# A change to a kernel

A Trainium2 kernel in Tile for eight cores. Each change is traced through the code before it is run; then its result is given, and at the end why.

## The inputs

From the reference program:

~~~python
D_MODEL = 2048
BATCH = 1
SEQ = 512
DEPTH = 1
MIX_WIDTH = D_MODEL
CONV_CH = MIX_WIDTH // 2
CONV_GROUPS = 8
CONV_K = 31
GDN_HEAD_DIM = 128
GDN_V_HEADS = (MIX_WIDTH // 2) // GDN_HEAD_DIM
GDN_QK_HEADS = GDN_V_HEADS // 2
GDN_K_WIDTH = GDN_QK_HEADS * GDN_HEAD_DIM
GDN_V_WIDTH = GDN_V_HEADS * GDN_HEAD_DIM
SHORT_CONV_K = 4
CHUNK = 64
D_FF = ((8 * D_MODEL // 3 + 255) // 256) * 256
FFN_CONV_K = 3
EPS = 1e-6
IN_WIDTH = 2 * CONV_CH + 2 * GDN_K_WIDTH + 2 * GDN_V_WIDTH + 2 * GDN_V_HEADS
kernel_name = "hymba_style_conformer_conv_gated_deltanet_convffn"
_drawn_inputs = setup_float32
def setup_float32(seed: int = 0) -> dict:
    key = jax.random.key(0)
    ks = jax.random.split(key, 24)
    L = DEPTH
    def nrm(k, shape, scale):
        return jax.random.normal(k, shape, jnp.float32) * scale
    dt = jnp.exp(jax.random.uniform(ks[10], (L, GDN_V_HEADS), jnp.float32,
                                    np.log(1e-3).astype(np.float32), np.log(1e-1).astype(np.float32)))
    return {
        "x": nrm(ks[0], (BATCH, SEQ, D_MODEL), 1.0),
        "mix_norm_g": 1.0 + nrm(ks[1], (L, D_MODEL), 0.02),
        "w_in": nrm(ks[2], (L, D_MODEL, IN_WIDTH), D_MODEL ** -0.5),
        "conv_dw_w": nrm(ks[3], (L, CONV_K, CONV_CH), CONV_K ** -0.5),
        "conv_dw_b": nrm(ks[4], (L, CONV_CH), 0.02),
        "conv_ln_g": 1.0 + nrm(ks[5], (L, CONV_CH), 0.02),
        "conv_ln_b": nrm(ks[6], (L, CONV_CH), 0.02),
        "conv_pw_w": nrm(ks[7], (L, CONV_CH, CONV_CH), CONV_CH ** -0.5),
        "conv_pw_b": nrm(ks[8], (L, CONV_CH), 0.02),
        "gdn_conv_w": nrm(ks[9], (L, SHORT_CONV_K, 2 * GDN_K_WIDTH + GDN_V_WIDTH), SHORT_CONV_K ** -0.5),
        "gdn_a_log": jnp.log(jax.random.uniform(ks[11], (L, GDN_V_HEADS), jnp.float32, 1.0, 16.0)),
        "gdn_dt_bias": dt + jnp.log(-jnp.expm1(-dt)),
        "gdn_norm_g": 1.0 + nrm(ks[12], (L, GDN_HEAD_DIM), 0.02),
        "w_out": nrm(ks[13], (L, MIX_WIDTH, D_MODEL), MIX_WIDTH ** -0.5),
        "ffn_norm_g": 1.0 + nrm(ks[14], (L, D_MODEL), 0.02),
        "w_up": nrm(ks[15], (L, D_MODEL, 2 * D_FF), D_MODEL ** -0.5),
        "ffn_conv_w": nrm(ks[16], (L, FFN_CONV_K, D_FF), FFN_CONV_K ** -0.5),
        "ffn_conv_b": nrm(ks[17], (L, D_FF), 0.02),
        "w_down": nrm(ks[18], (L, D_FF, D_MODEL), D_FF ** -0.5),
        "final_norm_g": 1.0 + nrm(ks[19], (D_MODEL,), 0.02),
    }
def setup_float32(seed=0):
    import zlib
    import numpy as np
    out = dict(_drawn_inputs(seed))
    spreads = {}
    factors = {'mix_norm_g': 3.407,
     'conv_dw_b': 19.443,
     'conv_ln_g': 44.416,
     'conv_ln_b': 52.816,
     'conv_pw_b': 35.264,
     'gdn_norm_g': 7.378,
     'ffn_norm_g': 11.71,
     'ffn_conv_b': 16.857,
     'final_norm_g': 8.491}
    for name, (base, spread) in spreads.items():
        noise = np.random.default_rng([zlib.crc32(name.encode()), seed]).standard_normal(out[name].shape)
        drawn = base * np.exp(spread * noise) if base else spread * noise
        out[name] = __import__('jax').numpy.asarray(drawn.astype(out[name].dtype))
    for name, factor in factors.items():
        out[name] = (out[name] * factor).astype(out[name].dtype)
    return out
def setup_inputs():
    return {k: jnp.asarray(v).astype(jnp.bfloat16) for k, v in setup_float32(0).items()}
~~~

## The kernel

This version passes the check below. Parts that the changes do not touch are left out, as marked.

~~~python
from concourse import mybir
import concourse.bass as bass
BF = mybir.dt.bfloat16
F32 = mybir.dt.float32
I32 = mybir.dt.int32
ALU = mybir.AluOpType
ACTF = mybir.ActivationFunctionType
GRP = [list(range(8))]
EPS = 1e-6
AX8 = ("core_a", "core_b", "hbm")
def input_shard_spec():
    return {
        "ffn_norm_g": (None, AX8),
        "conv_dw_w": (None, None, AX8),
        "conv_dw_b": (None, AX8),
        "conv_ln_g": (None, AX8),
        "conv_ln_b": (None, AX8),
        "conv_pw_w": (None, None, AX8),
        "conv_pw_b": (None, AX8),
        "w_out": (None, None, AX8),
        "ffn_conv_w": (None, None, AX8),
        "ffn_conv_b": (None, AX8),
        "w_down": (None, AX8, None),
    }
def kernel(tc, ins, outs):
    nc = tc.nc
    out = outs[0]
    PE, DVE, ACT, POOL, SP = nc.tensor, nc.vector, nc.scalar, nc.gpsimd, nc.sync
    with tc.sbuf_pool(name="keep", bufs=1) as kp, tc.psum_pool(name="ps", bufs=1) as pp:
        mix_cm = tc.sbuf_pool(name="mix", bufs=1)
        mp = mix_cm.__enter__()
        def T(shape, dt=BF, name=None, pool=None, tag=None, bufs=None):
            kw = {}
            if tag is not None:
                kw["tag"] = tag
            if bufs is not None:
                kw["bufs"] = bufs
            return (pool or mp).tile(shape, dt, name=name, **kw)
        def PS(shape, dt=F32, name=None, tag="ps", bufs=4):
            return pp.tile(shape, dt, name=name, tag=tag, bufs=bufs)
        def sync_dep(inst, on, why):
            tc.add_manual_dep(inst.ins, on.ins.name, mybir.DependencyInfo(mybir.DependencyClass.Sync, mybir.DependencyReason.DATA),
                              reason=why)
# ... lines 44 to 59 left out
        def xs(t, c):
            return x2[c // 2][:, t, c % 2, :]
        def ld_w(dst, off, rows=slice(0, 2048)):
            return SP.dma_start(out=dst, in_=win[rows, off].rearrange("(k p) c -> p k c", p=128))
        def rsqrt(dst, src, scale):
            n = dst.shape[0]
            ACT.activation(dst, src, ACTF.Ln, scale=scale, bias=epst[0:n])
            ACT.activation(dst, dst, ACTF.Exp, scale=-0.5)
        xg = T([128, 16, 512], name="xg")
        class Proj:
            def __init__(self, w, s, nm, tk=slice(0, 512)):
                self.w, self.s, self.nm, self.tk, self.p = w, s, nm, tk, None
            def go(self, k0, k1):
                if self.p is None:
                    self.p = PS([128, self.tk.stop - self.tk.start], name=f"pj{self.nm}", tag="acc")
                for k in range(k0, k1):
                    PE.matmul(self.p[:], self.w[:, k, self.s, :], xg[:, k, self.tk], start=(k == 0), stop=(k == 15))
# ... lines 77 to 137 left out
            def lm(ls):
                for l in ls:
                    DVE.tensor_scalar(tmpm[:, l % 4, :], yl[:], float(1 << l), -1.0, ALU.is_ge, ALU.mult)
                for l in ls:
                    DVE.scalar_tensor_tensor(lmask[:, l, :], yl[:], float(2 << l), tmpm[:, l % 4, :], ALU.is_lt, ALU.mult)
            def squares(c, ts=(0, 1, 2, 3)):
                for t in ts:
                    if t % 2 == 0 or (t, c) == (3, 3):
                        junk = T([128, 512], name=f"junk{c}{t}", tag="SQ", bufs=2)
                        DVE.scalar_tensor_tensor(junk[:], xs(t, c), 1.0, xs(t, c), ALU.mult, ALU.mult, accum_out=ss[:, t, c:c + 1])
                    else:
                        junk = T([128, 512], name=f"junk{c}{t}", tag="SG", bufs=2)
                        ACT.activation(junk[:], xs(t, c), ACTF.Square, accum_out=ss[:, t, c:c + 1])
# ... lines 151 to 155 left out
            def row_rstd():
                DVE.tensor_reduce(sst[:], ss[:], mybir.AxisListType.X, ALU.add)
                rsqrt(rst[:], sst[:], 1.0 / 2048)
                for c in range(4):
                    DVE.tensor_scalar(dgt[:, c, :], identf[:], rst[:, c:c + 1], None, ALU.mult)
            def row_bcast():
                for c in range(4):
                    PE.matmul(psr[:, c * 128:(c + 1) * 128], onesf[:], dgt[:, c, :], start=True, stop=True)
# ... lines 164 to 252 left out
        wo = [T([128, 8, 256], name=f"wo{i}", pool=kp, tag=f"xgh1{i}") for i in range(2)]
        def load_wo():
            for i in range(2):
                SP.dma_start(out=wo[1 - i][:], in_=ins["w_out"][0, 1024 - 1024 * i:2048 - 1024 * i, :].rearrange(
                    "(k p) c -> p k c", p=128))
        ENG = {mybir.EngineType.PE, mybir.EngineType.Activation, mybir.EngineType.DVE}
        man = tc.manual_schedule(engines=ENG)
        man.__enter__()
        def clampy(src, nm, n=512):
            y = T([128, n], name=f"y{nm}", tag="YC", bufs=2)
            DVE.tensor_scalar(y[:], src, -43.0, None, ALU.max)
            return y
        def sig1(y, nm, n=512):
            e = T([128, n], F32, name=f"e{nm}", tag="f32", bufs=5)
            ACT.activation(e[:], y[:], ACTF.Exp, scale=-1.0)
            return e
        def sig2(e):
            ACT.activation(e[:], e[:], ACTF.Ln, bias=1.0)
        def sig3(e, nm, n=512):
            g = T([128, n], name=f"g{nm}", tag="SG", bufs=2)
            ACT.activation(g[:], e[:], ACTF.Exp, scale=-1.0)
            return g
        def sigm(y, nm, n=512):
            e = sig1(y, nm, n)
            sig2(e)
            return sig3(e, nm, n)
        def scaled(i, nm):
            buf = T([128, 515], name=f"cb{nm}")
            DVE.memset(buf[:, 0:3], 0.0)
            return buf, [lambda h=h: DVE.tensor_tensor(
                buf[:, 3 + 256 * h:259 + 256 * h], kq8[h][:, bass.ds(hpv * 2 + i, 1), :].rearrange("p o f -> p (o f)"),
                rsb[:, 256 * h:256 * h + 256], ALU.mult) for h in range(2)]
        def scaled_ps(psrc, nm):
            buf = T([128, 515], name=f"cb{nm}")
            DVE.memset(buf[:, 0:3], 0.0)
            DVE.tensor_tensor(buf[:, 3:515], psrc[:], rsb[:], ALU.mult)
            return buf
        def short_conv(buf, d0, nm, t0=0, n=512):
            pc = PS([128, n], name=f"pc{nm}")
            for j in range(4):
                PE.matmul(pc[:], dgs[:, d0 + j, :], buf[:, t0 + j:t0 + j + n], start=(j == 0), stop=(j == 3))
            return pc
        pv = Proj(wvz, 0, "v")
        pz = [Proj(wvz, 1, f"z{h}", slice(256 * h, 256 * h + 256)) for h in range(2)]
        row_bcast()
        for h in range(2):
# ... lines 299 to 375 left out
        V = {}
        def ag_in():
            V["ag"] = T([128, 512], name="ag", tag="A2")
            DVE.tensor_tensor(V["ag"][:], pg.p[:], rsb[:], ALU.mult)
            V["yag"] = clampy(V["ag"][:], "a")
        def facs():
            fac = T([128, 4, 4], F32, name="fac")
            DVE.tensor_copy(fac[:, 0, :], lnb[:])
            DVE.tensor_copy(fac[:, 3, :], pgr[:, :, 127])
            DVE.tensor_tensor(fac[:, 1, :], lnb[:], gc[:], ALU.add)
            DVE.tensor_tensor(fac[:, 2, :], fac[:, 3, :], gc[:], ALU.subtract)
            V["ef"] = T([128, 4, 4], F32, name="ef")
            ACT.activation(V["ef"][:], fac[:], ACTF.Exp)
            V["dmn"] = T([128, 4, 128], F32, name="dmn", tag="dmn")
            DVE.tensor_scalar(V["dmn"][:], dif[:], 0.0, None, ALU.min)
        def eg_():
            V["eg"] = T([128, 4, 128], name="eg")
            ACT.activation(V["eg"][:], pgr[:], ACTF.Exp)
# ... lines 394 to 400 left out
        def level_mask(l, h):
            cs = slice(2 * h, 2 * h + 2)
            (DVE if l < 3 else POOL).tensor_tensor(nl[:, l, cs], lb[:, cs], lmask[:, l, :].unsqueeze(1).to_broadcast([128, 2, 128]), ALU.mult)
# ... lines 404 to 426 left out
        def later(fn, cost=0.0):
            fill.append((cost, fn))
        def F(us):
            while fill and us > 0:
                cost, fn = fill.pop(0)
                fn()
                us -= cost
            while fill and fill[0][0] == 0.0:
                fill.pop(0)[1]()
        def mm(pj, k0, k1):
            for k in range(k0, k1):
                later(lambda k=k: pj.go(k, k + 1), 0.263 * (pj.tk.stop - pj.tk.start) / 512)
        def sig_steps(key, y, n=512):
            def a():
                V["e" + key] = sig1(y(), key, n)
            def b():
                sig2(V["e" + key])
            def c():
                V["g" + key] = sig3(V["e" + key], key, n)
            return a, b, c
        def ub_in():
            av = T([128, 512], name="av", tag="A1")
            DVE.tensor_tensor(av[:], pa.p[:], rsb[:], ALU.mult)
            ub = T([128, 542], name="ub")
            DVE.memset(ub[:, 0:30], 0.0)
            DVE.tensor_tensor(ub[:, 30:542], V["ga"][:], av[:], ALU.mult)
            V["ub"] = ub
        def dT_():
            V["dT"] = T([128, 4, 128], name="dT")
            ACT.activation(V["dT"][:], V["dmn"][:], ACTF.Exp)
            DVE.tensor_tensor(V["dT"][:], V["dT"][:], minc[:].unsqueeze(1).to_broadcast([128, 4, 128]), ALU.mult)
        def dgs_v():
            for i in range(8, 12):
                DVE.tensor_scalar(dgs[:, i, :], identb[:], prmA[:, i:i + 1], None, ALU.mult)
        prm = T([128, 5], F32, name="prm")
        cb = T([128, 1], F32, name="cb")
        def col(i):
            return prm[:, i:i + 1]
        def conv_par():
            pstb = PS([128, 5], BF, name="pstb")
            PE.transpose(pstb[:], prmb[:], identb[0:5, 0:5])
            DVE.tensor_copy(prm[:], pstb[:])
            dwb = T([128, 1], name="dwb")
            DVE.tensor_copy(dwb[:], pstb[:, 0:1])
            V["dwb"] = dwb
        def conv_par2():
            dwb = V["dwb"]
            pcb = PS([128, 1], name="pcb")
            PE.matmul(pcb[:], cmat[:], dwb[:], start=True, stop=True)
            DVE.tensor_copy(cb[:], pcb[:])
        pus = {}
        def conv_mm(h, j):
            if j == 0:
                pus[h] = PS([128, 256], name=f"pu{h}", tag="acc")
            PE.matmul(pus[h][:], dgw[:, j, :], V["ub"][:, j + 256 * h:j + 256 * h + 256], start=(j == 0), stop=(j == 30))
        def gather(dst, src, stream, pat="R p f -> S p R f"):
            with tc.collective(replica_groups=GRP, shared_outs=[dst], sems=1, stream=stream) as cc:
                inc = cc.remote_dma_broadcast_einops(dst, src, remote_sem=cc.sems[0], repeat=pat)
                cc.wait_inc(cc.sems[0], inc, acquire=[dst])
# ... lines 486 to 488 left out
        def tail(h):
            W = {}
            def s1():
                W["sq"] = T([128, 256], name=f"sqc{h}", tag="SQ", bufs=2)
                ACT.activation(W["sq"][:], pus[h][:], ACTF.Square, bias=cb[:])
            def s2():
                pvr = PS([128, 256], name=f"pvr{h}")
                PE.matmul(pvr[:], onesm[:], W["sq"][:], start=True, stop=True)
                W["rl"] = T([128, 256], F32, name=f"rl{h}", tag="f32", bufs=5)
                rsqrt(W["rl"][:], pvr[:], 1.0)
            def s3(mid=None):
                un = T([128, 256], F32, name=f"un{h}", tag="f32", bufs=5)
                DVE.scalar_tensor_tensor(un[:], pus[h][:], cb[:], W["rl"][:], ALU.add, ALU.mult)
                if mid:
                    mid()
                DVE.tensor_scalar(un[:], un[:], col(1), col(2), ALU.mult, ALU.add)
                W["un"] = un
                W["y"] = clampy(un[:], f"u{h}", 256)
            def s4(*mids):
                e = sig1(W["y"], f"u{h}", 256)
                if mids:
                    mids[0]()
                sig2(e)
                if mids:
                    mids[1]()
                W["g"] = sig3(e, f"u{h}", 256)
            def s5():
                um = T([128, 256], name=f"umine{h}")
                DVE.tensor_tensor(um[:], W["un"][:], W["g"][:], ALU.mult)
                gather(uall[:, :, h * 256:(h + 1) * 256], um[:], f"u{h}")
            return s1, s2, s3, s4, s5
        pps = {}
        def pointwise(h, k0=0, k1=8):
            tk = slice(h * 256, (h + 1) * 256)
            if k0 == 0:
                pps[h] = PS([128, 256], name=f"pp{h}", tag="acc")
            pp_ = pps[h]
            for k in range(k0, k1):
                PE.matmul(pp_[:], wpw[:, k, :], uall[:, k, tk], start=(k == 0), stop=(k == 7))
            if k1 < 8:
                return
            am = T([128, 256], name=f"amine{h}")
            ACT.activation(am[:], pp_[:], ACTF.Identity, bias=col(3))
            gather(aall[:, :, tk], am[:], f"a{h}")
        def kt():
            pkt = PS([128, 4, 128], BF, name="pkt")
            for c in range(4):
                PE.transpose(pkt[:, c, :], kn[:, c, :], identb[:])
            kT = T([128, 4, 128], name="kT", tag="YC", bufs=2)
            ACT.copy(kT[:], pkt[:])
            V["kbg"] = T([128, 4, 128], name="kbg")
            V["kd"] = T([128, 4, 128], name="kd")
            for nm, i in (("kbg", 1), ("kd", 2)):
                POOL.tensor_tensor(V[nm][:], kT[:], V["ef"][:, i, :].unsqueeze(2).to_broadcast([128, 4, 128]), ALU.mult)
        def v1():
            V["vb0"] = scaled_ps(pv.p, "v")
        def v4():
            pvt = PS([128, 4, 128], BF, name="pvt")
            for c in range(4):
                PE.transpose(pvt[:, c, :], V["vs"][:, c * 128:(c + 1) * 128], identb[:])
            V["vb"] = T([128, 4, 128], name="vb")
            for c in range(4):
                DVE.tensor_scalar(V["vb"][:, c, :], pvt[:, c, :], V["ef"][:, 0, c:c + 1], None, ALU.mult)
        def conv_steps(key, buf, d0):
            def one(j):
                if j == 0:
                    V["pc" + key] = PS([128, 512], name=f"pc{key}")
                PE.matmul(V["pc" + key][:], dgs[:, d0 + j, :], buf()[:, j:j + 512], start=(j == 0), stop=(j == 3))
                if j == 3:
                    V["y" + key] = clampy(V["pc" + key][:], key)
            return [(lambda j=j: one(j), 0.263) for j in range(4)]
        def v3():
            V["vs"] = T([128, 512], name="sv")
            DVE.tensor_tensor(V["vs"][:], V["pcv"][:], V["gv"][:], ALU.mult)
        def q3():
            V["qs"] = T([128, 512], name="sq")
            DVE.tensor_tensor(V["qs"][:], V["pcq"][:], V["gq"][:], ALU.mult)
            V["sqq"] = T([128, 512], name="sqq", tag="SQ", bufs=2)
            DVE.tensor_tensor(V["sqq"][:], V["qs"][:], V["qs"][:], ALU.mult)
        def q4():
            pn = PS([128, 512], name="pnq")
            PE.matmul(pn[:], onesb[:, 0:128], V["sqq"][:], start=True, stop=True)
            r = T([128, 512], F32, name="rq", tag="f32", bufs=5)
            rsqrt(r[:], pn[:], 1.0)
            V["qn"] = T([128, 4, 128], name="qn")
            DVE.scalar_tensor_tensor(V["qn"][:].rearrange("p c f -> p (c f)"), V["qs"][:], 128.0 ** -0.5, r[:], ALU.mult, ALU.mult)
        def q5():
            pqk = PS([128, 4, 128], name="pqk")
            for c in range(4):
                PE.matmul(pqk[:, c, :], kn[:, c, :], V["qn"][:, c, :], start=True, stop=True)
            V["pqk"] = pqk
            V["qk"] = T([128, 4, 128], name="qk")
            V["qg"] = T([128, 4, 128], name="qg")
            POOL.tensor_tensor(V["qg"][:], V["qn"][:], V["eg"][:], ALU.mult)
        zs = T([128, 512], name="zs")
        def z1(h):
            tk = slice(h * 256, h * 256 + 256)
            V[f"zz{h}"] = T([128, 256], name=f"zz{h}", tag=f"A{2 - h}")
            DVE.tensor_tensor(V[f"zz{h}"][:], pz[h].p[:], rsb[:, tk], ALU.mult)
            V[f"yz{h}"] = clampy(V[f"zz{h}"][:], f"z{h}", 256)
        z3 = [sig_steps(f"z{h}", lambda h=h: V[f"yz{h}"], 256) for h in range(2)]
        def z2(h):
            DVE.tensor_tensor(zs[:, h * 256:h * 256 + 256], V[f"zz{h}"][:], V[f"gz{h}"][:], ALU.mult)
        t0, t1 = tail(0), tail(1)
        def cm(h, j0, j1):
            for j in range(j0, j1):
                later(lambda j=j: conv_mm(h, j), 0.131)
        prf = T([128, 26], F32, name="prf", pool=kp)
        gfin = T([128, 256], name="gfin", pool=kp)
        selb = T([128, 2, 32], name="selb", pool=kp)
        bsum = T([128, 128], F32, name="bsum", pool=kp)
        def ffn_par():
            pst3 = PS([128, 26], BF, name="pst3")
            PE.transpose(pst3[:], prm3[:], identb[0:26, 0:26])
            DVE.tensor_copy(prf[:], pst3[:])
        def ffn_sel():
            selq = T([128, 128], name="selq")
            xm = T([128, 128], I32, name="xm", tag="YC", bufs=2)
            DVE.tensor_scalar(xm[:], ii[:], 112, None, ALU.bitwise_and)
            DVE.scalar_tensor_tensor(selq[:], jj[:], 16.0, xm[:], ALU.mult, ALU.is_equal)
            V["selq"] = selq
        def tail_sel():
            xm2 = T([128, 128], I32, name="xm2", tag="YC", bufs=2)
            DVE.tensor_scalar(xm2[:], xo[:], 15, None, ALU.bitwise_and)
            DVE.tensor_scalar(bsum[:], xm2[:], 0.0, None, ALU.is_equal)
            xm3 = T([128, 32], I32, name="xm3")
            DVE.tensor_scalar(xm3[:], jj[:, 0:32], 15, None, ALU.bitwise_and)
            for q in range(2):
                DVE.scalar_tensor_tensor(selb[:, q, :], ii[:, 0:32], -16.0 * q, xm3[:], ALU.add, ALU.is_equal)
        def ffn_par2():
            selq = V["selq"]
            pgf = PS([128, 256], name="pgf")
            PE.matmul(pgf[:], selq[0:8, :], g8[:], start=True, stop=True)
            ACT.copy(gfin[:], pgf[:])
        x1g, ssr, xres, p1s, xbs = [], [], [], {}, []
        def wo_1(h, m, k0, k1):
            tk = slice(h * 256, (h + 1) * 256)
            w, src = (wo[1], oall) if h == 0 else (wo[0], aall)
            if k0 < 0:
                p1s[h, m] = PS([128, 256], name=f"p1{h}{m}", tag="acc")
                for t in range(2):
                    PE.matmul(p1s[h, m][:, t * 128:(t + 1) * 128], xr[:, 2 * h + t, m * 128:(m + 1) * 128], identb[:],
                              start=(t == 0), stop=False, skip_group_check=True)
            for k in range(max(k0, 0), k1):
                PE.matmul(p1s[h, m][:], w[:, k, m * 128:(m + 1) * 128], src[:, k, tk], start=False, stop=False,
                          skip_group_check=True)
        def send(dst, src, stream, pat):
            with tc.collective(replica_groups=GRP, shared_outs=[dst], sems=1, stream=stream) as cc:
                inc = cc.remote_dma_broadcast_einops(dst, src, remote_sem=cc.sems[0], repeat=pat)
                cc.wait_inc(cc.sems[0], inc, acquire=[dst])
        def wo_2(h):
            tk = slice(h * 256, (h + 1) * 256)
            w, src = (wo[0], aall) if h == 0 else (wo[1], oall)
            xb = T([128, 2, 256], name=f"xb{h}", pool=kp)
            xgm = T([128, 2, 256], name=f"xgm{h}", pool=kp)
            sqx = T([128, 2, 256], name=f"sqx{h}", tag="SQ", bufs=2)
            xgh = [T([128, 8, 256], name=f"xgh{h}{m}", pool=kp, tag=f"xgh{h}{m}") for m in range(2)]
            ssm = T([1, 256], F32, name=f"ssm{h}", pool=kp)
            ssh = T([8, 256], F32, name=f"ssh{h}", pool=kp)
            pss = PS([1, 256], name=f"pss{h}")
            xbs.append(xb)
            x1g.append(xgh)
            ssr.append(ssh)
            for m in range(2):
                p1 = p1s[h, m]
                for k in range(8):
                    PE.matmul(p1[:], w[:, k, m * 128:(m + 1) * 128], src[:, k, tk], start=False,
                              stop=(k == 7), skip_group_check=True)
                if m == 0:
                    DVE.tensor_scalar(xgm[:, m, :], p1[:], prf[:, m:m + 1], None, ALU.mult)
                else:
                    ACT.activation(xgm[:, m, :], p1[:], ACTF.Copy, scale=prf[:, m:m + 1])
                send(xgh[m][:], xgm[:, m, :], f"x{h}{m}", "R p t -> S p R t")
            for m in range(2):
                ACT.activation(sqx[:, m, :], p1s[h, m][:], ACTF.Square)
                V["gate"] = DVE.tensor_copy(xb[:, m, :], p1s[h, m][:])
            def rest():
                for m in range(2):
                    PE.matmul(pss[:], onesb[:, 0:1], sqx[:, m, :], start=(m == 0), stop=(m == 1))
                DVE.tensor_copy(ssm[:], pss[:])
                send(ssh[:], ssm[:], f"x{h}0", "R p t -> S (R p) t")
            return rest
        pgus = {}
        def up_mm(h, m, halves=(0, 1)):
            def xk(k):
                return x1g[h][k % 2][:, k // 2, :]
            ks = list(range(0, 16, 2)) + list(range(1, 16, 2))
            if m < 5:
                if (h, m) not in pgus:
                    pgus[h, m] = PS([128, 2, 256], name=f"pgu{h}{m}", tag="acc")
                pgu = pgus[h, m]
                for half in halves:
                    for s in range(2):
                        for k in ks[8 * half:8 * half + 8]:
                            PE.matmul(pgu[:, s, :], wup[:, k, s, m * 128:m * 128 + 128], xk(k),
                                      start=(s == 0 and k == 0), stop=(k == 15), skip_group_check=True)
            else:
                pgu = PS([128, 256], name=f"pgu{h}{m}", tag="acc")
                for k in ks:
                    PE.matmul(pgu[:], wupt[:, k].rearrange("p s f -> p (s f)"), xk(k), start=(k == 0), stop=(k == 15))
            pgus[(h, m)] = pgu
        def put(*items):
            for it in items:
                if callable(it):
                    later(it)
                elif callable(it[0]):
                    later(*it)
                elif it[0] is conv_in:
                    cm(*it[1:])
                else:
                    mm(*it)
        conv_in = object()
        a3, q3s, v3s = (sig_steps("a", lambda: V["yag"]), sig_steps("q", lambda: V["yq"]), sig_steps("v", lambda: V["yv"]))
        CV = conv_in
        put((pv, 8, 14), (pv, 14, 16), v1, a3[0], dgs_v, (conv_par, 0.1), a3[1],
            lambda: lm((4, 5, 6)), (conv_par2, 0.05), a3[2], *conv_steps("q", lambda: qb, 4), q3s[0], q3s[1], *conv_steps("v", lambda: V["vb0"], 8), v3s[0],
            (pa, 10, 12), q3s[2], (pa, 12, 16), v3s[1], ub_in, q3, v3s[2], (kt, 0.27), (pz[0], 0, 8), v3, (q4, 0.27), (pz[0], 8, 12), (CV, 0, 0, 8), dT_,
            (v4, 0.27), (CV, 0, 8, 31), (pz[0], 12, 16), t0[0], load_wo, (CV, 1, 0, 2), t0[1], (CV, 1, 2, 6), t0[2], lambda: z1(0), (CV, 1, 6, 8), ffn_sel)
        for l in range(1, 7):
            m2, tn2, tt2 = [], [], []
            for h in range(2):
                pm = PS([128, 2, 128], name=f"pm{l}{h}")
                for c in range(2):
                    PE.matmul(pm[:, c, :], nl[:, l, 2 * h + c, :], tt[h][:, c, :], start=True, stop=True)
                m = T([128, 2, 128], name=f"m2{l}{h}", tag=f"m2{h}", bufs=2)
                ACT.copy(m[:], pm[:])
                m2.append(m)
            if l < 6:
                for h in range(2):
                    level_mask(l + 1, h)
            F(0.8)
            for h in range(2):
                p = PS([128, 2, 128], name=f"pt{l}{h}")
                for c in range(2):
                    PE.matmul(p[:, c, :], tn[h][:, c, :], m2[h][:, c, :], start=True, stop=(h == 0))
                    if h == 1:
                        PE.matmul(p[:, c, :], identb[:], tt[h][:, c, :], start=False, stop=True)
                t_ = T([128, 2, 128], name=f"tt{l}{h}", tag=f"tt{h}", bufs=2)
                if h == 0:
                    DVE.tensor_tensor(t_[:], p[:], tt[h][:], ALU.add)
                else:
                    ACT.copy(t_[:], p[:])
                tt2.append(t_)
                if l < 6:
                    p = PS([128, 2, 128], name=f"pq{l}{h}")
                    for c in range(2):
                        PE.matmul(p[:, c, :], m2[h][:, c, :], tn[h][:, c, :], start=True, stop=True)
                    t_ = T([128, 2, 128], name=f"tn{l}{h}", tag=f"tn{h}", bufs=2)
                    DVE.tensor_tensor(t_[:], p[:], tn[h][:], ALU.add)
                    tn2.append(t_)
            F(0.6)
            tt = tt2
            tn = tn2
        def tts(c):
            return tt[c // 2][:, c % 2, :]
        while "vb" not in V or "qn" not in V:
            F(0.1)
        F(1.25)
        man2 = tc.manual_schedule(engines=ENG)
        man2.__enter__()
        ef, kbg, kd, vb = (V[n] for n in ("ef", "kbg", "kd", "vb"))
        def conv1(j0, j1):
            for j in range(j0, j1):
                conv_mm(1, j)
        pw_ = PS([128, 4, 128], name="pw_")
        for c in range(1, 3):
            PE.matmul(pw_[:, c, :], tts(c), kbg[:, c, :], start=True, stop=True)
        pwT = PS([128, 4, 128], name="pwT")
        for c in range(1, 4):
            PE.matmul(pwT[:, c, :], kbg[:, c, :], tts(c), start=True, stop=True)
        pu2 = PS([128, 4, 128], name="pu2")
        uu = T([128, 4, 128], name="uu")
        for c in range(3):
            PE.matmul(pu2[:, c, :], tts(c), vb[:, c, :], start=True, stop=True)
        wt = T([128, 4, 128], name="wt")
        ACT.copy(wt[:, 1:3], pw_[:, 1:3])
        ACT.copy(uu[:, 0:3], pu2[:, 0:3])
        q5()
        qk, qg = V["qk"], V["qg"]
        DVE.tensor_tensor(qk[:], V["pqk"][:], V["dT"][:], ALU.mult)
        F(0.4)
        pA = PS([128, 3, 128], name="pA", tag="acc")
        for c in range(1, 3):
            PE.matmul(pA[:, c, :], wt[:, c, :], kd[:, c, :], start=True, stop=True)
        nwT = T([128, 4, 128], name="nwT")
        ACT.activation(nwT[:, 1:4], pwT[:, 1:4], ACTF.Copy, scale=-1.0)
        aT = T([128, 3, 128], name="aT")
        for c in range(1, 3):
            DVE.scalar_tensor_tensor(aT[:, c, :], identf[:], ef[:, 3, c:c + 1], pA[:, c, :], ALU.mult, ALU.subtract)
        F(0.5)
        st = T([128, 4, 128], name="st")
        pvn = [PS([128, 2, 128], name=f"pvn{h}") for h in range(2)]
        po = [PS([128, 2, 128], name=f"po{h}") for h in range(2)]
        vn = [T([128, 2, 128], name=f"vn{h}") for h in range(2)]
        def vnew(c):
            PE.matmul(pvn[c // 2][:, c % 2, :], tts(c), vb[:, c, :], start=True, stop=(c == 0))
            if c > 0:
                PE.matmul(pvn[c // 2][:, c % 2, :], nwT[:, c, :], st[:, c, :], start=False, stop=True)
        def outp(c):
            PE.matmul(po[c // 2][:, c % 2, :], vn[c // 2][:, c % 2, :], qk[:, c, :], start=True, stop=(c == 0))
            if c > 0:
                PE.matmul(po[c // 2][:, c % 2, :], st[:, c, :], qg[:, c, :], start=False, stop=True)
        O = [{}, {}]
        def nrm_a(h):
            O[h]["sq"] = T([128, 256], name=f"osq{h}", tag="SQ", bufs=2)
            ACT.activation(O[h]["sq"][:], po[h][:].rearrange("p c f -> p (c f)"), ACTF.Square)
        def nrm_b(h):
            O[h]["pos"] = PS([128, 256], name=f"pos{h}")
            PE.matmul(O[h]["pos"][:], onesm[:], O[h]["sq"][:], start=True, stop=True)
        def nrm_c1(h):
            O[h]["ro"] = T([128, 256], F32, name=f"ro{h}", tag="f32", bufs=5)
            ACT.activation(O[h]["ro"][:], O[h]["pos"][:], ACTF.Ln, bias=epst[:])
        def nrm_c2(h):
            ACT.activation(O[h]["ro"][:], O[h]["ro"][:], ACTF.Exp, scale=-0.5)
        def nrm_c(h):
            nrm_c1(h)
            nrm_c2(h)
        def nrm_d(h):
            tk = slice(h * 256, (h + 1) * 256)
            rz = T([128, 256], F32, name=f"rz{h}", tag="f32", bufs=5)
            DVE.scalar_tensor_tensor(rz[:], O[h]["ro"][:], col(4), zs[:, tk], ALU.mult, ALU.mult)
            om = T([128, 256], name=f"omine{h}")
            DVE.tensor_tensor(om[:], po[h][:].rearrange("p c f -> p (c f)"), rz[:], ALU.mult)
            gather(oall[:, :, tk], om[:], f"o{h}")
        def state(c):
            pS = PS([128, 128], name=f"pS{c}")
            PE.matmul(pS[:], kd[:, c, :], uu[:, c, :], start=True, stop=(c == 0))
            if c > 0:
                PE.matmul(pS[:], aT[:, c, :], st[:, c, :], start=False, stop=True)
            DVE.tensor_copy(st[:, c + 1, :], pS[:])
        state(0)
        vnew(0)
        F(0.5)
        state(1)
        vnew(1)
        ACT.copy(vn[0][:], pvn[0][:])
        F(0.4)
        state(2)
        outp(0)
        outp(1)
        nrm_a(0)
        F(1000.0)
        z3[0][0]()
        t0[3](z3[0][1], lambda: None)
        t0[4]()
        z3[0][2]()
        z2(0)
        conv1(8, 12)
        pz[1].go(0, 4)
        conv1(12, 18)
        nrm_b(0)
        conv1(18, 22)
        vnew(2)
        vnew(3)
        nrm_c1(0)
        nrm_c2(0)
        ACT.copy(vn[1][:], pvn[1][:])
        nrm_d(0)
        conv1(22, 31)
        t1[0]()
        pz[1].go(4, 8)
        pointwise(0)
        t1[1]()
        ffn_par()
        wo_1(0, 0, -1, 0)
        outp(2)
        outp(3)
        nrm_a(1)
        ffn_par2()
        wo_1(0, 1, -1, 0)
        nrm_b(1)
        nrm_c(1)
        t1[2]()
        t1[3]()
        t1[4]()
        wo_1(0, 0, 0, 8)
        wo_1(0, 1, 0, 8)
        rest0 = wo_2(0)
        pz[1].go(8, 16)
        z1(1)
        for f in z3[1]:
            f()
        pointwise(1)
        rest0()
        z2(1)
        nrm_d(1)
        tail_sel()
        up_mm(0, 0)
        wo_1(1, 0, -1, 8)
        wo_1(1, 1, -1, 8)
        wo_2(1)()
        man2.__exit__(None, None, None)
        mix_cm.__exit__(None, None, None)
        late_cm = tc.sbuf_pool(name="late", bufs=1, reuse_waits="tile")
        lp = late_cm.__enter__()
        act = T([128, 6, 512], name="act", pool=lp)
        gus = [T([128, 2, 514], name=f"gu{m}", pool=lp) for m in range(6)]
        for m in range(6):
            DVE.memset(gus[m][:, 0, 0:2], 0.0)
        DVE.memset(act[64:128, 5, :], 0.0)
        rs2 = []
        def rstd2(h):
            pr2 = PS([128, 256], name=f"pr2{h}")
            PE.matmul(pr2[:], onesf[0:8, :], ssr[h][:], start=True, stop=True)
            r2 = T([128, 256], F32, name=f"r2{h}", pool=lp)
            rsqrt(r2[:], pr2[:], 1.0 / 2048)
            rs2.append(r2)
        def up(h, m):
            if (h, m) not in pgus:
                up_mm(h, m)
            up_a(h, m)
            up_b(h, m)
        acts = {}
        def up_a(h, m):
            M = 128 if m < 5 else 64
            gu = gus[m]
            o = h * 256
            pgu = pgus[(h, m)]
            if m == 0:
                rstd2(h)
            if m < 5:
                DVE.tensor_tensor(gu[:, :, 2 + o:258 + o], pgu[:], rs2[h][:].unsqueeze(1).to_broadcast([128, 2, 256]), ALU.mult)
            else:
                for s in range(2):
                    ps_ = slice(64 * s, 64 * s + 64)
                    DVE.tensor_tensor(gu[0:64, s, 2 + o:258 + o], pgu[ps_, :], rs2[h][ps_, :], ALU.mult)
            if m < 5:
                ws = [prf[0:M, 2 + 5 * w + m:3 + 5 * w + m] for w in range(3)]
                bb = prf[0:M, 17 + m:18 + m]
            else:
                ws = [prf[0:M, 22 + w:23 + w] for w in range(3)]
                bb = prf[0:M, 25:26]
            c1 = T([128, 256], name=f"c1{h}{m}", pool=lp, tag="c1", bufs=2)
            c2 = T([128, 256], name=f"c2{h}{m}", pool=lp, tag="c2", bufs=2)
            DVE.tensor_scalar(c1[0:M], gu[0:M, 0, o:o + 256], ws[0], bb, ALU.mult, ALU.add)
            DVE.scalar_tensor_tensor(c2[0:M], gu[0:M, 0, o + 1:o + 257], ws[1], c1[0:M], ALU.mult, ALU.add)
            c3 = T([128, 256], name=f"c3{h}{m}", pool=lp, tag="c3", bufs=2)
            DVE.scalar_tensor_tensor(c3[0:M], gu[0:M, 0, o + 2:o + 258], ws[2], c2[0:M], ALU.mult, ALU.add)
            e = T([128, 256], F32, name=f"fe{h}{m}", pool=lp, tag="fe", bufs=2)
            c5 = T([128, 256], name=f"c5{h}{m}", pool=lp, tag="c5", bufs=2)
            DVE.tensor_scalar(c5[0:M], c3[0:M], -43.0, None, ALU.max)
            ACT.activation(e[0:M], c5[0:M], ACTF.Exp, scale=-1.0)
            ACT.activation(e[0:M], e[0:M], ACTF.Ln, bias=1.0)
            sl = T([128, 256], name=f"sl{h}{m}", pool=lp, tag="sl", bufs=2)
            ACT.activation(sl[0:M], e[0:M], ACTF.Exp, scale=-1.0)
            c4 = T([128, 256], name=f"c4{h}{m}", pool=lp, tag="c4", bufs=2)
            DVE.tensor_tensor(c4[0:M], c3[0:M], gu[0:M, 1, 2 + o:258 + o], ALU.mult)
            acts[h, m] = sl, c4
        def up_b(h, m):
            M = 128 if m < 5 else 64
            sl, c4 = acts[h, m]
            DVE.tensor_tensor(act[0:M, m, h * 256:h * 256 + 256], sl[0:M], c4[0:M], ALU.mult)
        parts, rows, O2 = {}, {}, {}
        pds = {}
        def down_mm(t, ccs=range(4), ks=range(6)):
            if t not in parts:
                parts[t] = T([128, 2048], name=f"part{t}", pool=lp, tag="part", bufs=2)
            part = parts[t]
            for cc4 in ccs:
                cs = slice(cc4 * 512, (cc4 + 1) * 512)
                if t == 3 and cc4 == 3:
                    for i in range(2):
                        c0 = 1536 + 256 * i
                        pd = PS([128, 256], name=f"pd3{3 + i}", tag="acc")
                        for k in range(6):
                            PE.matmul(pd[:], act[:, k, 384:512], wdn[:, k, c0:c0 + 256], start=(k == 0), stop=(k == 5))
                        (DVE.tensor_copy if i == 0 else ACT.copy)(part[:, c0:c0 + 256], pd[:])
                    continue
                if 0 in ks:
                    pds[t, cc4] = PS([128, 512], name=f"pd{t}{cc4}", tag="acc")
                pd = pds[t, cc4]
                for k in ks:
                    PE.matmul(pd[:], act[:, k, t * 128:(t + 1) * 128], wdn[:, k, cs], start=(k == 0), stop=(k == 5))
                if 5 not in ks:
                    continue
                if cc4 < 3:
                    ACT.copy(part[:, cs], pd[:]) if cc4 % 2 == 0 else DVE.tensor_copy(part[:, cs], pd[:])
                else:
                    ACT.copy(part[:, 1536:1792], pd[:, 0:256])
                    DVE.tensor_copy(part[:, 1792:2048], pd[:, 256:512])
        def down(t):
            down_mm(t)
            reduce_rows(t)
        def reduce_rows(t):
            part = parts[t]
            red = T([128, 256], name=f"red{t}", pool=lp)
            with tc.collective(replica_groups=GRP, shared_outs=[red[:]], shared_ins=[part[:]], sems=1, stream=f"s{t}") as cc:
                inc = cc.remote_dma_broadcast_einops(red[:], part[:], remote_sem=cc.sems[0],
                                                     reduce="R (S j) (q f) -> S (q j) f", sizes=dict(q=8), op=ALU.add)
                cc.wait_inc(cc.sems[0], inc, acquire=[red[:]], acquire_for_writing=[part[:]])
            rows[t] = red
        def swap(t, q0, q1):
            tile = T([16 * q1, 8, 256] if q0 == 0 else [128, q1 - q0, 256], name=f"r8{t}{q0}", pool=lp)
            dst = tile[:]
            src = parts[t][:, 256 * q0:256 * q1]
            with tc.collective(replica_groups=GRP, shared_outs=[dst], sems=1, stream=f"s{t}{q0}") as cc:
                inc = cc.remote_dma_broadcast_einops(dst, src, remote_sem=cc.sems[0],
                                                     rearrange="R (S j) (q f) -> S (q j) R f" if q0 == 0 else
                                                     "R (S j) (q f) -> S (R j) q f", sizes=dict(q=q1 - q0))
                cc.wait_inc(cc.sems[0], inc, acquire=[dst])
            rows.setdefault(t, []).append(tile)
        def fin_a(t):
            sy = T([128, 1], F32, name=f"sy{t}", pool=lp, tag="sy", bufs=2)
            jk = T([128, 256], name=f"jk{t}", pool=lp, tag="jk", bufs=2)
            if t < 3:
                y = T([128, 256], F32, name=f"y{t}", pool=lp, tag="y", bufs=2)
                DVE.tensor_tensor(y[:], rows[t][:], xres[t // 2][:, t % 2, :], ALU.add)
            else:
                y = PS([128, 256], name=f"y{t}", tag="acc")
                PE.matmul(y[:], identb[:], xres[t // 2][:, t % 2, :], start=True, stop=False, skip_group_check=True)
                for r_ in range(8):
                    PE.matmul(y[0:96, :], identb[0:96, 0:96], rows[t][0][:, r_, :], start=False, stop=(r_ == 7), skip_group_check=True)
                for q in range(2):
                    PE.matmul(y[96:128, :], selb[:, q, :], rows[t][1][:, q, :], start=False, stop=(q == 1), skip_group_check=True)
            if t == 3:
                V["fo3"] = T([128, 256], name="fo3", pool=lp)
                DVE.tensor_tensor(V["fo3"][:], y[:], gfin[:], ALU.mult)
            ACT.activation(jk[:], y[:], ACTF.Square, accum_out=sy[:])
            O2[t] = [y, sy]
        def fin_b(t):
            pf = PS([128, 1], name=f"pf{t}")
            PE.matmul(pf[:], bsum[:], O2[t][1][:], start=True, stop=True)
            rf = T([128, 1], F32, name=f"rf{t}", pool=lp, tag="rf", bufs=2)
            rsqrt(rf[:], pf[:], 1.0 / 2048)
            yg = T([128, 256], F32, name=f"yg{t}", pool=lp, tag="yg", bufs=2)
            DVE.tensor_tensor(yg[:], O2[t][0][:], gfin[:], ALU.mult)
            O2[t] = yg, rf
        held = []
        def fin_c(t):
            yg, rf = O2[t]
            fo = T([128, 256], name=f"fo{t}", pool=lp)
            V["fo"] = DVE.tensor_scalar(fo[:], yg[:], rf[:], None, ALU.mult)
            ev = T([128, 2048], name=f"ev{t}", pool=lp)
            n = 8 if t < 3 else 4
            for q in range(0, 8, n):
                dst = ev[:, 256 * q:256 * (q + n)]
                with tc.collective(replica_groups=GRP, shared_outs=[dst], sems=1, stream=f"f{t}{q}") as cc:
                    inc = cc.remote_dma_broadcast_einops(dst, fo[16 * q:16 * (q + n), :], remote_sem=cc.sems[0],
                                                         repeat="R (q j) f -> S (R j) (q f)", sizes=dict(q=n))
                    cc.wait_inc(cc.sems[0], inc, acquire=[dst])
                held.append((out[0, t * 128:(t + 1) * 128, 256 * q:256 * (q + n)], dst))
            while held and t != 2:
                o_, i_ = held.pop(0)
                SP.dma_start(out=o_, in_=i_)
        def fin_last():
            t = 3
            fin_a(t)
            y, sy = O2[t]
            fo = V["fo3"]
            ev = T([128, 2048], name=f"ev{t}", pool=lp)
            for q in (0, 4):
                gather_cols(ev[:, 256 * q:256 * q + 1024], fo[16 * q:16 * q + 64, :], f"f{t}{q}", 4)
            pf = PS([128, 1], name=f"pf{t}")
            PE.matmul(pf[:], bsum[:], sy[:], start=True, stop=True)
            rf = T([128, 1], F32, name=f"rf{t}", pool=lp, tag="rf", bufs=2)
            rf_i = ACT.activation(rf[:], pf[:], ACTF.Ln, scale=1.0 / 2048, bias=epst[:])
            ACT.activation(rf[:], rf[:], ACTF.Exp, scale=-0.5)
            for o_, i_ in held:
                sync_dep(SP.dma_start(out=o_, in_=i_), rf_i, "the last exchanges go first")
            rt = T([128, 1], F32, name="rt", pool=lp)
            send(rt[:], rf[0:16, :], "rt", "R j o -> S (R j) o")
            eo = T([128, 2048], name="eo", pool=lp)
            for q in (0, 4):
                cs = slice(256 * q, 256 * q + 1024)
                DVE.tensor_scalar(eo[:, cs], ev[:, cs], rt[:], None, ALU.mult)
                SP.dma_start(out=out[0, t * 128:(t + 1) * 128, cs], in_=eo[:, cs])
        def gather_cols(dst, src, stream, n):
            with tc.collective(replica_groups=GRP, shared_outs=[dst], sems=1, stream=stream) as cc:
                inc = cc.remote_dma_broadcast_einops(dst, src, remote_sem=cc.sems[0],
                                                     repeat="R (q j) f -> S (R j) (q f)", sizes=dict(q=n))
                cc.wait_inc(cc.sems[0], inc, acquire=[dst])
        def final(t):
            fin_a(t)
            fin_b(t)
            fin_c(t)
# ... lines 1064 to 1067 left out
        tc.add_manual_dep(wt_i.ins, V["gate"].ins.name, mybir.DependencyInfo(mybir.DependencyClass.NoSync, mybir.DependencyReason.DATA),
# ... lines 1069 to 1134 left out
~~~

## The check

Each version is built for the chip and then run in the instruction-level simulator with its race detector on. The run must end, and the outputs must be finite and agree with the reference within bounds. A version can fail by a data race, a semaphore race, a deadlock, NaN or inf, wrong values, a read of memory that it has not written, or a refusal by the build. The simulator fills memory that was never written with NaN and refuses most reads of bytes that still belong to an earlier tile. Tile gives a tile its slot at its first write; tiles of one tag take their slots in the order in which the code first writes them, while other ready work may be reordered; a deadlock over slots is found when the kernel is built.

## Change 1, to the kernel above

~~~diff
--- before.py
+++ after.py
@@ -703,7 +703,7 @@
         put((pv, 8, 14), (pv, 14, 16), v1, a3[0], dgs_v, (conv_par, 0.1), a3[1],
             lambda: lm((4, 5, 6)), (conv_par2, 0.05), a3[2], *conv_steps("q", lambda: qb, 4), q3s[0], q3s[1], *conv_steps("v", lambda: V["vb0"], 8), v3s[0],
             (pa, 10, 12), q3s[2], (pa, 12, 16), v3s[1], ub_in, q3, v3s[2], (kt, 0.27), (pz[0], 0, 8), v3, (q4, 0.27), (pz[0], 8, 12), (CV, 0, 0, 8), dT_,
-            (v4, 0.27), (CV, 0, 8, 31), (pz[0], 12, 16), t0[0], load_wo, (CV, 1, 0, 2), t0[1], (CV, 1, 2, 6), t0[2], lambda: z1(0), (CV, 1, 6, 8), ffn_sel)
+            (v4, 0.27), (CV, 0, 8, 31), t0[0], (pz[0], 12, 16), load_wo, t0[1], (CV, 1, 0, 6), t0[2], lambda: z1(0), (CV, 1, 6, 8), ffn_sel)
         for l in range(1, 7):
             m2, tn2, tt2 = [], [], []
             for h in range(2):
@@ -743,7 +743,7 @@
             return tt[c // 2][:, c % 2, :]
         while "vb" not in V or "qn" not in V:
             F(0.1)
-        F(1.25)
+        F(2.2)
         man2 = tc.manual_schedule(engines=ENG)
         man2.__enter__()
         ef, kbg, kd, vb = (V[n] for n in ("ef", "kbg", "kd", "vb"))
@@ -827,16 +827,16 @@
         outp(0)
         outp(1)
         nrm_a(0)
+        F(0.5)
+        nrm_b(0)
         F(1000.0)
-        z3[0][0]()
-        t0[3](z3[0][1], lambda: None)
+        t0[3](z3[0][0], z3[0][1])
         t0[4]()
         z3[0][2]()
         z2(0)
         conv1(8, 12)
         pz[1].go(0, 4)
         conv1(12, 18)
-        nrm_b(0)
         conv1(18, 22)
         vnew(2)
         vnew(3)
~~~

### Trace

1. Hunk by hunk.
 - `put`: `t0[0]` moves ahead of `(pz[0], 12, 16)`, and `t0[1]` ahead of every `(CV, 1, ...)`. Touches SQ (`sqc0`), ps (`pvr0`), f32 (`rl0`) and acc (`pus1`).
 - `F(1.25)` becomes `F(2.2)`: more fill is emitted before `man2`.
 - `F(0.5)` and `nrm_b(0)` are added before `F(1000.0)`: ps (`pos0`), SQ (`osq0`).
 - `t0[3](z3[0][0], z3[0][1])`: `ez0` now comes after `eu0` (f32, SG). The old `nrm_b(0)` goes.

2. The fill must be run by hand, since `F` decides where each step is emitted. Costs: 0.263 for a 512-wide step, 0.1315 for `pz[0]`, 0.131 for a conv step. `F` pops while `us > 0`, then drains zero-cost heads.
 - l=1: 4 then 3 steps of `pv`.
 - l=2: through the second q conv step, then the first v conv step.
 - l=3: through `pa` 10, then `pa` 11–13.
 - l=4: through `pz[0]` 0 (`kt` leaves 0.004), then 1–5.
 - l=5: through `pz[0]` 10, then 11 and `pus0` j=0–3.
 - l=6: j=4–7, `dT_`, `v4` (0.794), j=8; then j=9–13.
 Both `vb` and `qn` exist, so the `while` loop adds nothing. Left for `pus0`: j=14–30, 17 steps. This assumes `fill` is empty before `put`; its creation is in left-out lines.

3. Old budgets from there: 1.25 gives j=14–23, 0.4 gives 24–27, 0.5 gives 28–30 and `pz[0]` 12. The next 0.5 ends at `conv_mm(1, 0)`, and 0.4 at `conv_mm(1, 4)`. So `t0[2]`, `z1(0)` and `ffn_sel` fell in `F(1000.0)`.

4. New budgets. `F(2.2)`: 16 steps make 2.096, so all 17 go, and zero-cost `t0[0]` drains after them. `F(0.4)`: three `pz[0]` steps make 0.3945, so the fourth goes too; `load_wo` and `t0[1]` drain. `F(0.5)` after `aT`: `conv_mm(1, 0..3)`. `F(0.5)` after `vnew(0)`: j=4, 5 (0.262), `t0[2]`, `z1(0)`, j=6 (0.393), j=7 (0.524); the drain loop then pops `ffn_sel`. The fill is empty before `state(1)`.

5. Is early `t0[0]` or `t0[1]` harmful? `pus0` has j=30 before `t0[0]`, and `sqq` was read by `q4`. `pvr0` needs a ps slot: `pw_` was read by the `wt` copy already emitted. No fault there. `pus1` finds acc room with `pz0`, `pus0` and `pA` beside it.

6. Does early `ffn_sel` get a YC slot? The tag has `bufs=2`. `t0[2]` writes `yu0` through `clampy`, `z1(0)` writes `yz0`, then `xm = T([128, 128], I32, name="xm", tag="YC", bufs=2)` is third. `yu0` is read only by `sig1(W["y"], ...)` in `t0[3]`; `yz0` only by `z3[0][0]`. Both are now after `F(1000.0)`. Thus DVE stops at `xm` until ACT reaches `t0[3]`.

7. Can ACT get there? Under `manual_schedule(engines=ENG)` PE, ACT and DVE keep code order. ACT must first do `nrm_a(0)`, which reads `po[0]` from `outp(0)` and `outp(1)`. PE issues `state(2)` ahead of those, and its `aT[:, 2, :]` matmul reads `st[:, 2, :]`. That is written by `DVE.tensor_copy(st[:, c + 1, :], pS[:])` of `state(1)`, which stands behind `xm` on DVE.
 The cycle: DVE `xm` waits for ACT `sig1`; ACT waits at `nrm_a(0)` for PE; PE waits in `state(2)` for DVE's copy behind `xm`. `vnew(1)` needs only `st[:, 1, :]`, so it does not break or lengthen it. With their code order fixed by `manual_schedule`, neither ScalarE nor VectorE can step past. In the old order `ffn_sel` followed `nrm_a(0)`, and ACT reached `sig1` freely.

8. Remaining places. `s4` calls `mids[0]` after `sig1` and `mids[1]` after `sig2`, so `ez0` is written before its Ln; `yz0` exists; f32 holds `un0`, `eu0`, `ez0`, within five. `nrm_b(0)` reads `osq0` written just above by `nrm_a(0)`; `pos0` beside `po0` and `pvn1` fits four slots. The added `F(0.5)` finds an empty fill.

9. One fault stands: a slot cycle over YC, fixed by code order on three engines and so independent of timing. It is met when the build orders the slots, before any value is computed. The remaining doubt is unseen earlier fill items. The forecast is a deadlock.

Verdict before the run: it deadlocks (chance of passing: 5 in 100).

### Result

The version deadlocked.

~~~text
concourse.bass_interp.DeadlockException: Deadlock detected!
Tile xm_1134 (needed by I-1135, InstTensorScalarPtr from kernel.py::607) is waiting for a slot of tag 'YC' of pool 'mix' (bufs=2); all of that tag's slots are held by yu0_1125, yz0_1129.
If the tiles on a line above must be live at the same time, raise bufs= for their tag or give some of them another tag.
Core 0, ins I-1136, InstTensorScalarPtr from kernel.py::608 deadlocked waiting for instruction I-1135, InstTensorScalarPtr from kernel.py::607 to complete in instruction I-1136
Core 0, ins I-1140, InstTensorCopy from kernel.py::818 deadlocked waiting for instruction I-1136, InstTensorScalarPtr from kernel.py::608 to start in instruction I-1140
Core 0, ins I-1146, InstMatmult from kernel.py::817 deadlocked waiting for instruction I-1140, InstTensorCopy from kernel.py::818 to complete in instruction I-1146
Core 0, ins I-1147, InstTensorCopy from kernel.py::818 deadlocked waiting for instruction I-1146, InstMatmult from kernel.py::817 to complete in instruction I-1147
Core 0, ins I-1147, InstTensorCopy from kernel.py::818 deadlocked waiting for instruction I-1140, InstTensorCopy from kernel.py::818 to start in instruction I-1147
Core 0, ins I-1148, InstMatmult from kernel.py::788 deadlocked waiting for instruction I-1146, InstMatmult from kernel.py::817 to start in instruction I-1148
Core 0, ins I-1149, InstMatmult from kernel.py::788 deadlocked waiting for instruction I-1148, InstMatmult from kernel.py::788 to start in instruction I-1149
Core 0, ins I-1150, InstMatmult from kernel.py::790 deadlocked waiting for instruction I-1148, InstMatmult from kernel.py::788 to start in instruction I-1150
Core 0, ins I-1150, InstMatmult from kernel.py::790 deadlocked waiting for instruction I-1149, InstMatmult from kernel.py::788 to start in instruction I-1150
Core 0, ins I-1152, InstActivation from kernel.py::794 deadlocked waiting for in
~~~

## Trying a fix

Steps 6 and 7 found this cycle. Tile xm_1134 wants a YC slot (bufs=2) while yu0_1125 and yz0_1129 hold both. I-1135/I-1136 are ffn_sel's DVE pair; I-1140, I-1146 and I-1147 are state copies and the matmul queued behind it. The message is cut at I-1152. ffn_sel must follow both readers.

~~~diff
--- before.py
+++ after.py
@@ -704,5 +704,5 @@
             lambda: lm((4, 5, 6)), (conv_par2, 0.05), a3[2], *conv_steps("q", lambda: qb, 4), q3s[0], q3s[1], *conv_steps("v", lambda: V["vb0"], 8), v3s[0],
             (pa, 10, 12), q3s[2], (pa, 12, 16), v3s[1], ub_in, q3, v3s[2], (kt, 0.27), (pz[0], 0, 8), v3, (q4, 0.27), (pz[0], 8, 12), (CV, 0, 0, 8), dT_,
-            (v4, 0.27), (CV, 0, 8, 31), t0[0], (pz[0], 12, 16), load_wo, t0[1], (CV, 1, 0, 6), t0[2], lambda: z1(0), (CV, 1, 6, 8), ffn_sel)
+            (v4, 0.27), (CV, 0, 8, 31), t0[0], (pz[0], 12, 16), load_wo, t0[1], (CV, 1, 0, 6), t0[2], lambda: z1(0), (CV, 1, 6, 8))
         for l in range(1, 7):
             m2, tn2, tt2 = [], [], []
@@ -835,4 +835,5 @@
         z3[0][2]()
         z2(0)
+        ffn_sel()
         conv1(8, 12)
         pz[1].go(0, 4)
~~~

Both YC readers, the first Exp steps of u0 and z0, now stand ahead of xm in code, and the state copies no longer queue behind it. selq is still written before ffn_par2 reads it. The next YC tile, yu1, comes after selq has read xm. No tile or byte is added. The remaining risk is a ps, f32 or SQ cycle hidden by the first one; counts of the live tiles leave room in each. Chance of passing: 90 in 100.

The patched version passed the check.

The run confirms that the early `t0[0]`, `nrm_b(0)` and larger `F(2.2)` pass once `ffn_sel` moves; the patched version was not run on a chip. It cures the fault but gives up `ffn_sel` as fill: its DVE work now stands behind `z2(0)`. "`ffn_sel` must follow both readers" is too strong: one freed slot is enough, and by the code a place ahead of `t0[2]` would also serve. `xm2` in `tail_sel` already follows the readers of `yu1` and `yz1`.

## Why change 1 failed

The rule is slot ownership plus fixed code order, and it comes from the code: `xm` can be written once either holder of a `YC` slot has had its last read, and an in-order engine that waits for such a read must not have, behind the wait, work which that read needs in order to run.

Before the change the same tag and readers stood there, but the budgets left `ffn_sel` to `F(1000.0)`, after `nrm_a(0)`. No work that ACT needed to reach a `sig1` call was then queued behind `xm` on DVE.

On a chip. The build stops while the instructions are being ordered, so no program exists and nothing reaches a chip.

The trace in hindsight. The forecast was right. Step 7 decided it, resting on the fill run of steps 2 to 4 and the slot count of step 6. The budgets recount exactly: 17 `pus0` steps left, 16 × 0.131 = 2.096 below 2.2, and 4 × 0.131 = 0.524 above 0.5. Step 2 rested on a guess that `fill` is empty before `put`, since the list's creation is left out. The message does not show that list, but it puts `xm` ahead of the copy in `state(1)`, which is all that the doubt in step 9 bore on. The early `t0[0]` and `t0[1]` of step 5, and the new `t0[3]` order of step 8, also stand in the patched version, which passed.

To carry over. When a change alters the budgets of a fill queue under fixed engine order, rerun the pops, the zero-cost drain included, and check that a tile of a full tag is not first written ahead of work on the same engine without which none of the tag's slots can be freed.
